# A change to a kernel

A Trainium2 kernel in Tile. Each change is traced through the code before it is run; then its result is given, and at the end why.

## The inputs

From the reference program:

~~~python
D_MODEL = 1024
BATCH = 1
SEQ = 512
DEPTH = 1
DEC_BATCH = 8
DEC_SEQ = 4
PAST_LEN = 4096
PAGE_SIZE = 128
N_META = 16
N_HEADS = 8
QK_NOPE_DIM = 64
QK_ROPE_DIM = 32
V_HEAD_DIM = 64
Q_RANK = 256
KV_RANK = 256
CONV_CH = 512
CONV_WIDTH = 31
D_FF = 2816
ROPE_THETA = 10000.0
EPS = 1e-6
Q_BLOCK = 128
ATTN_WIDTH = N_HEADS * V_HEAD_DIM
MIX_WIDTH = ATTN_WIDTH + CONV_CH
Q_HEAD_DIM = QK_NOPE_DIM + QK_ROPE_DIM
IN_COLS = Q_RANK + KV_RANK + QK_ROPE_DIM + 2 * CONV_CH
SOFTMAX_SCALE = Q_HEAD_DIM ** -0.5
kernel_name = "hybrid_mla_conformer_conv_step"
_first_inputs = setup_inputs
_narrow_inputs = setup_inputs
~~~

The reference program's inputs, by name, type and shape:

~~~text
x_prompt: float32 [1, 512, 1024]
x_sample: float32 [8, 4, 1024]
cache_kv_latent: float32 [1, 320, 128, 256]
cache_k_rope: float32 [1, 320, 128, 32]
state_conv: float32 [1, 8, 30, 512]
page_table: int32 [8, 32]
meta_tokens: float32 [16, 1024]
ffn1_norm: float32 [1, 1024]
ffn1_w_gate: float32 [1, 1024, 2816]
ffn1_w_up: float32 [1, 1024, 2816]
ffn1_w_down: float32 [1, 2816, 1024]
mix_norm: float32 [1, 1024]
w_in: float32 [1, 1024, 1568]
q_norm: float32 [1, 256]
w_uq: float32 [1, 256, 768]
kv_norm: float32 [1, 256]
w_uk: float32 [1, 256, 8, 64]
w_uv: float32 [1, 256, 8, 64]
conv_w: float32 [1, 31, 512]
conv_b: float32 [1, 512]
conv_ln_g: float32 [1, 512]
conv_ln_b: float32 [1, 512]
attn_grp_norm: float32 [1, 512]
conv_grp_norm: float32 [1, 512]
w_out: float32 [1, 1024, 1024]
ffn2_norm: float32 [1, 1024]
ffn2_w_gate: float32 [1, 1024, 2816]
ffn2_w_up: float32 [1, 1024, 2816]
ffn2_w_down: float32 [1, 2816, 1024]
final_norm: float32 [1024]
~~~

## The kernel

This version passes the check below. Parts that the changes do not touch are left out, as marked.

~~~python
from contextlib import ExitStack
import concourse.bass as bass
import concourse.tile as tile
from concourse import mybir
from concourse._compat import with_exitstack
F32 = mybir.dt.float32
F32R = mybir.dt.float32r
I32 = mybir.dt.int32
AF = mybir.ActivationFunctionType
ALU = mybir.AluOpType
AX = mybir.AxisListType
D = 1024
KD = 8
FF = 2816
NF = 22
GROUPS = (8, 7, 7)
PLAIN1 = 5
PLAIN = 4
NP = 528
NS = 32
T = NP + NS
# ... lines 22 to 24 left out
NQ = T - META
HQ = NQ // 2
S0 = NQ - NS
H = 8
QT = 128
# ... lines 30 to 32 left out
NPOOL = 320
NEG = -1.0e30
# ... lines 35 to 41 stand in the diff
SC_LAT = 4.41
PT_LAT = 0.82
US_LAT = 4.96
UP_LAT = 0.5
# ... lines 46 to 55 stand in the diff
LAST_W = 30
STEPS = "q0k1plr23ue4567"
PLAN = [c for c in STEPS if c not in "pe"]
QS_LAT = 1.23
QN_LAT = 2.12
# ... lines 61 to 68 stand in the diff
C_SMASK = C_MASK + 128
C_END = C_SMASK + 64
# ... lines 71 to 77 left out
P_FIN = 36
P_CB = 44
# ... lines 80 to 115 left out
):
# ... lines 117 to 119 left out
    arena = ctx.enter_context(tc.tile_pool(name="arena", bufs=8))
    tmp = ctx.enter_context(tc.tile_pool(name="tmp", bufs=8))
    wpool = ctx.enter_context(tc.tile_pool(name="wpool", bufs=3))
    small = ctx.enter_context(tc.tile_pool(name="small", bufs=2))
    dram = ctx.enter_context(tc.tile_pool(name="dram", bufs=1, space=bass.MemoryType.DRAM))
    ps_s = ctx.enter_context(tc.tile_pool(name="ps_s", bufs=1, space=PS))
    slots = {"hq": 4, "x": 8, "y": 8, "z": 5, "w": 4, "g": 4}
    def U(tag, shape, dt=F32, name="u"):
        return arena.tile(shape, dt, tag=tag, bufs=slots[tag], name=name)
# ... lines 129 to 132 left out
    turn = [t for t in BANKS for _ in range(BANKS[t])]
    def MF():
        out = []
        for _ in range(2):
            turn.append(turn.pop(0))
            out.append(ps_s.tile([128, 512], F32, tag=turn[-1], bufs=BANKS[turn[-1]], name="mm"))
        return out
    def halves(fn, dst, ps, *srcs, r=slice(0, 128), n=HQ):
        for a in range(2):
            c = slice(a * n, a * n + n)
            last = fn(dst[:, c], ps[a][r, 0:n], *(x[:, c] for x in srcs))
        return last.ins
    def SS(shape, name="ss", who="mm"):
        return ps_s.tile(shape, F32, tag=BANK_OF[who], bufs=BANKS[BANK_OF[who]], name=name)
    def v_mul(o, i, x):
        return nc.vector.tensor_tensor(out=o, in0=i, in1=x, op=ALU.mult)
    def s_copy(o, i):
        return nc.scalar.activation(out=o, in_=i, func=AF.Copy)
# ... lines 151 to 160 left out
    pr_sb = const.tile([128, 64], I32, name="pr_sb")
    ln_sb = const.tile([128, 1], I32, name="ln_sb")
# ... lines 163 to 180 stand in the diff
                      "u": [(w_uq_t[0], 1024), (w_uq_t[1], 1024)]}.get(c) or [(w_in_t[4 + int(c, 16)], 1024)]:
            add_w(ap, n)
    add_w(w_uk_t, 1024)
# ... lines 184 to 190 stand in the diff
            subs.append((i, c0, min(512, n - c0)))
        if n == 0:
            for m in range(7):
                subs.append((i, m, 0))
    first_sub = {}
    for j, (i, c0, n) in enumerate(subs):
        first_sub.setdefault(i, j)
    raws, splits = {}, {}
    st = {"dma": 0, "split": 0, "use": 0}
    def w_dma(upto):
        while st["dma"] < min(upto, len(subs)):
            i, c0, n = subs[st["dma"]]
            if n == 0:
# ... lines 204 to 210 stand in the diff
                continue
            t = wpool.tile([128, n], F32, tag="wr", bufs=3, name="wr")
            nc.sync.dma_start(out=t, in_=stream[i][0][:, c0:c0 + n])
            raws[st["dma"]] = t
            dma_free[0] = max(dma_free[0], clock[0]) + n * WEIGHT_TIME
            st["dma"] += 1
    def w_split(upto):
        while st["split"] < min(upto, len(subs)):
            j = st["split"]
            n = subs[j][2]
            w_dma(j + 1)
            if n == 0:
                splits[j] = seven(*subs[j][0:2])
                st["split"] += 1
                w_dma(j + 8)
                continue
            raw = raws.pop(j)
# ... lines 228 to 237 stand in the diff
        w = {0: a11, 4: a11, 5: a12, 6: a22}[m] if m in (0, 4, 5, 6) else raws[i, "s"]
# ... lines 239 to 252 stand in the diff
            raws.pop((i, "a"))
        return hi, lo
    class Weights:
        def __init__(self):
            self.i = st["use"]
            self.j = first_sub[self.i]
            st["use"] += 1
        def at(self, c, n=128):
            j = self.j + c // 512
            c %= 512
            w_split(j + 1)
            hi, lo = splits[j]
            return hi[:, c:c + n], lo[:, c:c + n]
        def product(self, m):
            w_split(self.j + m + 1)
            return splits[self.j + m]
        def spent(self, m):
            splits.pop(self.j + m)
            w_split(self.j + m + 4)
        def done(self, c):
            j = self.j + c // 512
            splits.pop(j)
            w_split(j + 4)
    def mm3(ps, wh, wl, xh, xl, n, first, last, m=128):
# ... lines 277 to 286 left out
    class Ev:
# ... lines 288 to 290 left out
        def set(self, val=None, after=0.0):
            self.at = clock[0] + after
            self.val = val
# ... lines 294 to 296 left out
    class Sleep:
        def __init__(self, us):
            self.us = us
# ... lines 300 to 306 left out
    def run():
        while procs:
# ... lines 309 to 321 left out
            if not ready:
                assert nxt is not None, "processes wait for each other"
# ... lines 324 to 327 left out
            try:
                y = next(p[4])
# ... lines 330 to 334 left out
            elif isinstance(y, Sleep):
                p[2] = clock[0] + y.us
            else:
                clock[0] += y
# ... lines 339 to 344 stand in the diff
            for j in range(4):
                nc.tensor.matmul(
                    out=p1[32 * j:32 * j + 32, :], lhsT=ones_c[:, 0:32], rhs=ssum[:, t0 + q * j:t0 + q * j + q],
# ... lines 348 to 351 left out
        r0, r1, rx = (r[:, i] for i in range(3))
        if times != 1.0:
            newton3(p1, r0, r1, rx, scale, times)
        else:
            newton(p1, r0, r1, scale)
        nc.vector.tensor_copy(out=r1.bitcast(F32R), in_=r0)
# ... lines 358 to 360 left out
    def newton3(p1, r0, r1, rx, scale=1.0, times=1.0):
# ... lines 362 to 365 left out
        nc.vector.tensor_scalar(out=r0.bitcast(I32), in0=i, scalar1=-1.0, scalar2=1597463007.0, op0=ALU.mult, op1=ALU.add)
        for n in range(3):
            f = times if n == 2 else 1.0
            nc.vector.tensor_tensor(out=r1, in0=x, in1=r0, op=ALU.mult)
            nc.vector.scalar_tensor_tensor(out=r1, in0=r1, scalar=-0.5 * f, in1=r0, op0=ALU.mult, op1=ALU.mult)
            nc.vector.scalar_tensor_tensor(out=r0, in0=r1, scalar=1.5 * f, in1=r0, op0=ALU.add, op1=ALU.mult)
    def newton(p1, r0, r1, scale=1.0):
        nc.scalar.activation(out=r0, in_=p1, func=AF.Sqrt, scale=scale, bias=epsb[:, 0:1])
        nc.vector.reciprocal(out=r0, in_=r0)
        nc.vector.scalar_tensor_tensor(out=r1, in0=p1, scalar=EPS / scale, in1=r0, op0=ALU.add, op1=ALU.mult)
        nc.vector.scalar_tensor_tensor(out=r1, in0=r1, scalar=-0.5 * scale, in1=r0, op0=ALU.mult, op1=ALU.mult)
        nc.vector.scalar_tensor_tensor(out=r0, in0=r1, scalar=1.5, in1=r0, op0=ALU.add, op1=ALU.mult)
    def warm(n):
# ... lines 379 to 389 stand in the diff
            else:
                nc.vector.tensor_copy(out=rb[:, q * j:q * j + q], in_=p2)
    def rsqrt_proc(get_ssum, oi, ev, n=NQ, site=0, scale=1.0, times=1.0):
        q = n // 4
        r0 = rsqrt(get_ssum(), oi, q, 0, site, scale, times)
# ... lines 395 to 401 stand in the diff
        ev = Ev()
        def norm():
            yield Sleep(us)
# ... lines 405 to 424 stand in the diff
        return hs[k // 2][:, k % 2]
    class Split:
        def __init__(self, gain, n):
            self.g = gain
            self.n = n
            self.x = [None] * KD
            self.ssum = None
            self.ev = None
# ... lines 433 to 447 stand in the diff
        def __init__(self, ev, most=2):
            self.ev = ev
            self.most = most
            self.q = []
        def add(self, fn):
            self.q.append(fn)
            self.flush()
# ... lines 455 to 469 left out
    def late(inst):
        tc.add_manual_dep(inst.ins, (anchors.pop(0) if len(anchors) > 1 else anchors[0]).name, mybir.DependencyInfo(
            mybir.DependencyClass.Sync, mybir.DependencyReason.DATA), reason="not before the mixers come near")
        return inst
    class Combos:
        def __init__(self, xs):
            self.xs = xs
            self.n = xs.n // 2
# ... lines 478 to 487 stand in the diff
        def steps(self):
            n = self.n
            for k in range(4):
                x, sums = {}, self.sums[k]
                def norm(i, k=k, x=x):
                    x[i] = Tm([128, 2 * n], "xn")
                    nc.vector.scalar_tensor_tensor(out=x[i], in0=hk(k + 4 * i), scalar=col(self.xs.g + k + 4 * i),
                                                   in1=self.xs.ev.val, op0=ALU.mult, op1=ALU.mult)
                def add(i, j, a, b, op=ALU.subtract, x=x, sums=sums):
                    if i not in sums:
                        sums[i] = Tm([128, 2, n], "xt")
                    nc.vector.tensor_tensor(out=sums[i][:, j], in0=a(), in1=b(), op=op)
                def b(i, j, x=x):
                    return lambda: x[i][:, j * n:j * n + n]
                def t(i, j, sums=sums):
                    return lambda: sums[i][:, j]
                yield lambda: norm(0)
                yield lambda: self.split(k, ["b11"], x[0][:, 0:n], "g")
                yield lambda: norm(1)
                yield lambda: (add(0, 0, b(0, 1), b(0, 0)), add(0, 1, b(1, 1), t(0, 0)))
                yield lambda: self.split(k, ["t1", "t2"], sums[0].rearrange("p a b -> p (a b)"), "z" if k < 2 else self.tag)
                yield lambda: (add(1, 0, b(1, 1), b(0, 1)), add(1, 1, b(1, 0), t(0, 1)))
                yield lambda: (self.split(k, ["b21", "b22"], x[1], "z" if k < 2 else self.tag), x.clear(), sums.pop(0))
# ... lines 511 to 518 stand in the diff
        def mm(m, ps, name, first):
            wh, wl = w.product(m)
            for k in range(4):
                xh, xl = cb.at[name, k]
                c = slice(128 * k, 128 * k + 128)
                for j, (w_, x) in enumerate(((wh, xh), (wh, xl), (wl, xh))):
                    nc.tensor.matmul(out=ps, lhsT=w_[:, c], rhs=x, start=first and k == 0 and j == 0, stop=k == 3 and j == 2,
# ... lines 526 to 533 stand in the diff
            return s
        def add(out, a, b):
            nc.vector.tensor_tensor(out=out, in0=a, in1=b, op=ALU.add)
        b1, b2, b3 = bank(), bank(), bank()
        g = Tm([128, 2 * n], "gu")
        yield from mm(0, b1, "b11", True)
        s1 = snap(b1)
        yield from mm(1, b2, "t1", True)
        s5 = snap(b2)
        yield from mm(2, b1, "t2", False)
        u2 = snap(b1)
        yield from mm(3, b2, "b22", False)
        add(g[:, n:], b2, u2)
        u2 = None
        yield from mm(4, b1, "t3", False)
        add(b2, b1, s5)
        s5 = None
        yield from mm(5, b3, "b21", True)
# ... lines 552 to 554 left out
        yield from mm(6, b1, "t4", False)
        hv = Tm([128, 2 * n], "hv")
        for a, ps in ((0, b1), (1, b2)):
            c = slice(a * n, a * n + n)
# ... lines 559 to 572 stand in the diff
                f_all += 1
# ... lines 574 to 580 stand in the diff
                pair = [MF()]
                for kh in range(2):
                    for j in range(2):
                        if len(pair) == j:
                            yield from ev.room()
                            pair.append(MF())
                        for k in range(4 * kh, 4 * kh + 4):
                            mm3(pair[j], *w.at(1024 * kh + 512 * j + 128 * (k % 4)), xs.x[k][:, 0], xs.x[k][:, 1], n,
                                k == 0, k == KD - 1)
                            yield 0.715
                            ev.flush()
                            if plain < NF and xs.ev.ready:
# ... lines 593 to 605 stand in the diff
                        if j == 0:
                            last_silu[0] = nc.scalar.activation(out=t, in_=t, func=AF.Silu)
                        gu.append(t)
                    x = U("y", [128, 2, 2 * n], F32R, "hid")
# ... lines 610 to 616 stand in the diff
            if gi == len(GROUPS) - 1:
                xs.x = cb = None
                table = nc.scalar.activation(out=S1("first"), in_=epsb, func=AF.Sqrt)
                tc.add_manual_dep(table.ins, last_silu[0].ins.name, mybir.DependencyInfo(
                    mybir.DependencyClass.NoSync, mybir.DependencyReason.DATA), reason="not before the last table is done with")
            for d in range(KD):
                if tail is not None and gi == len(GROUPS) - 1:
                    if d == 0:
                        ends = tail.load(128 * nf)
                    elif d == KD - 2:
                        yield from tail.run(ends, hid)
# ... lines 628 to 635 left out
                last = halves(lambda o, i, x: nc.vector.scalar_tensor_tensor(
# ... lines 637 to 641 left out
    def proj(src, m=128, t0=0):
        w = Weights()
        ps = MM()
# ... lines 645 to 651 left out
    def latent_tile(src, ev, c, j, t0=0):
        yield from ev.room()
        ps = yield from proj(src, 128, t0)
        ev.add(lambda: halves(v_mul, c[:, j], ps, src.ev.val[:, t0:T], n=(T - t0) // 2))
        yield 0.715
    def latent_finish(c, gain, done):
# ... lines 658 to 663 left out
        hi = U("z", [128, 2, n], F32R, "lh")
        lo = U("z", [128, 2, n], F32R, "ll")
# ... lines 666 to 681 left out
    def conv_half(src, ev, j):
        yield from ev.room()
        ps = yield from proj(src)
        def evict():
            z = Tm(name="z")
            if j == 1:
                halves(v_mul, z, ps, src.ev.val, n=H2)
                nc.scalar.activation(out=z, in_=z, func=AF.Tanh, scale=0.5)
            else:
                halves(lambda o, i, x: nc.vector.scalar_tensor_tensor(out=o, in0=i, scalar=0.5, in1=x, op0=ALU.mult, op1=ALU.mult),
                       z, ps, src.ev.val, n=H2)
            zs.append(z)
# ... lines 694 to 700 left out
        late(nc.sync.dma_start(out=seg[:, :, 0:CW - 1], in_=state_t[:, ct]))
# ... lines 702 to 717 left out
    def split(a, eng, tag):
        o = U(tag, [128, 2, NQ], F32R, "mix")
        nc.scalar.activation(out=o[:, 0], in_=a, func=AF.Copy)
        eng.tensor_tensor(out=o[:, 1], in0=a, in1=o[:, 0].bitcast(F32), op=ALU.subtract)
        return o[:, 0], o[:, 1]
    def conv_proc():
        last_tap = None
        for ct in range(4):
            yield conv_in[ct]
            if ct % 2 == 0:
                acc2[ct // 2] = U("z", [128, 2, NQ], F32, "acc")
# ... lines 729 to 731 left out
            asm = a[:, S0:NQ].rearrange("p (b s) -> p b s", b=8)
            taps = par[:, P_CWT + ct * CW:P_CWT + (ct + 1) * CW]
            for b in range(0, 8, 4):
# ... lines 735 to 737 left out
                nc.gpsimd.tensor_tensor(out=t, in0=x, in1=taps.unsqueeze(1).unsqueeze(1).to_broadcast([128, 4, 4, CW]),
                                        op=ALU.mult)
# ... lines 740 to 757 stand in the diff
    def conv_sum(ct):
        if ct == 1:
            csum[0] = U("g", [128, NQ], F32, "cs")
            nc.gpsimd.tensor_tensor(out=csum[0], in0=acc(0), in1=acc(1), op=ALU.add)
        elif ct > 1:
            nc.gpsimd.tensor_tensor(out=csum[0], in0=csum[0], in1=acc(ct), op=ALU.add)
# ... lines 764 to 770 stand in the diff
                nc.vector.tensor_tensor(out=a, in0=a, in1=mu, op=ALU.subtract)
            yield 0.48
            yield Sleep(1.5)
        csum[0] = None
        s = [square(acc(ct)) for ct in range(4)]
        yield Sleep(CN_LAT)
        ev = Ev()
        yield from rsqrt_proc(lambda: s, 2, ev, site=4)
        s = []
        yield Sleep(1.0)
        for ct in range(4):
            a = acc(ct)
            nc.vector.scalar_tensor_tensor(out=a, in0=a, scalar=col(P_LG + ct), in1=ev.val, op0=ALU.mult, op1=ALU.mult)
# ... lines 784 to 794 left out
        for ct in range(4):
# ... lines 796 to 815 left out
    def load_chunk(i, after=None):
# ... lines 817 to 820 left out
        tiles = [U("w" if i % 3 == 0 and i <= LAST_W else "y", [128, 2, 512], F32, "page") for _ in range(4)]
        for pg in range(2):
            last = nc.gpsimd.indirect_dma_start(
# ... lines 824 to 834 left out
            for b in range(4):
                last_page[0] = nc.sync.dma_start(out=tiles[b][:, pg], in_=pool_c[bass.ds(vals[b], 1)].rearrange("o p c -> p (o c)")).ins
                if after is not None and pg == 0:
                    tc.add_manual_dep(last_page[0], after.name, mybir.DependencyInfo(mybir.DependencyClass.Sync, mybir.DependencyReason.DATA), reason="slots")
# ... lines 839 to 860 left out
        rope, tiles, _ = chunks[i]
        ps = SS([128, 2, 128], "sc", "sa")
# ... lines 863 to 880 left out
        _, tiles, _ = chunks.pop(i)
# ... lines 882 to 897 left out
        ps = SS([128, NS], "sn", "sa")
# ... lines 899 to 921 left out
        ps = SS([128, 2, 128], "ot", "sa")
# ... lines 923 to 989 left out
    at = [None, None]
# ... lines 991 to 1034 left out
    def unit_scores(i, qp, p, t):
# ... lines 1036 to 1038 left out
        for o in range(2):
# ... lines 1040 to 1049 left out
            pr = Tm([QT, NP], "pr")
# ... lines 1051 to 1070 left out
        ps = SS([128, 2, QT], "pt0", "pr")
        nc.tensor.transpose(out=ps[:, 1], in_=rl.rearrange("p o c -> p (o c)"), identity=ident)
        pt0 = ps[0:32 + META, 0]
        for o, pr in enumerate(prs):
# ... lines 1075 to 1077 left out
        for pr in prs:
# ... lines 1079 to 1094 left out
        ps = SS([128, QT], "po", "pr")
# ... lines 1096 to 1101 left out
    def prompt_worker(i, qp, units, done):
# ... lines 1103 to 1114 left out
        done.set(None, 0.6)
    hscr = dram.tile([128, KD, NQ], F32, name="hscr")
    def main():
        xs = Split(P_F1, T)
        for k in range(KD):
            if k % 2 == 0:
                hs[k // 2] = U("hq", [128, 2, T], F32, "h")
            nc.sync.dma_start(out=hk(k), in_=x_t[:, k, :])
            if k < 3:
                w_dma(k + 1)
        w_split(2)
# ... lines 1126 to 1132 stand in the diff
                late(nc.sync.dma_start(out=cst, in_=consts))
                late(nc.sync.dma_start(out=pg_sb, in_=pages))
                late(nc.sync.dma_start(out=pr_sb, in_=pages_rep))
                late(nc.sync.dma_start(out=ln_sb, in_=lane))
# ... lines 1137 to 1141 left out
            nc.sync.dma_start(out=hscr[:, d, :], in_=hk(d)[:, META:T])
# ... lines 1143 to 1147 left out
        late(nc.sync.dma_start(out=cosT, in_=rope_t[:, 0]))
        late(nc.sync.dma_start(out=sinT, in_=rope_t[:, 1]))
# ... lines 1150 to 1166 left out
        def sample_latent(c):
            a = Tm([128, 6, NS], "sl")
            sq, x, r0, r1 = a[:, 0:2], a[:, 2:4], a[:, 4], a[:, 5]
# ... lines 1170 to 1182 left out
            for h in (1, 0):
# ... lines 1184 to 1187 left out
                if h == 1:
# ... lines 1189 to 1191 left out
                    for b_ in range(4):
                        for i in range(4):
                            eng = nc.vector if (4 * b_ + i) % 16 < QSPLIT else nc.gpsimd
                            src = [q[32 * i:32 * i + 32, c:c + 2].rearrange("p j (g b s) -> p b g j s", g=2, b=4)[:, b_] for c in (8, 10)]
# ... lines 1196 to 1238 left out
        def prompt_queries():
# ... lines 1240 to 1261 left out
            for j in range(2):
# ... lines 1263 to 1269 left out
                for i in range(4):
                    hd = 4 * j + i
                    r0 = slice(32 * i, 32 * i + 32)
                    dst = qp[hd // 2][64:96, 0] if hd % 2 == 0 else qp[hd // 2][32:64, 1]
                    nc.gpsimd.tensor_tensor(out=dst, in0=t1[r0], in1=t2[r0], op=ALU.add)
# ... lines 1275 to 1277 left out
        def latents_end():
            yield from ev.drain()
            spawn(latent_finish(lat["c"], P_KV, c_ev), 0)
# ... lines 1281 to 1286 stand in the diff
            ps = SS([32, 256], "cn")
            for kk in range(2):
# ... lines 1289 to 1292 left out
            new_ev.set()
        spawn(conv_proc(), 0)
        steps = {"q": queries,  "p": prompt_latent, "k": lambda: latents(0), "l": lambda: latents(1), "r": rotary,
                 "u": prompt_queries, "e": latents_end}
        for c in STEPS:
            if c in steps:
# ... lines 1299 to 1354 left out
        class Tail:
            def load(self, n):
                raw = [U("x", [128, n], F32, "er") for _ in range(2)]
# ... lines 1358 to 1360 left out
                for i in range(2):
                    hi, lo = U("x", [128, n], F32R, "eh"), U("x", [128, n], F32R, "el")
# ... lines 1363 to 1366 left out
            def run(self, ends, hid):
# ... lines 1368 to 1372 left out
                steps = [self.norm(a, ps[a], hg[a]) for a in range(2)]
                nf = len(hid)
                for a in range(2):
                    for i in range(2):
# ... lines 1377 to 1387 left out
                        sq = Tm([128, HQ], "sq")
# ... lines 1389 to 1394 left out
            def norm(self, a, ps, hg):
                c = slice(a * HQ, a * HQ + HQ)
                r0 = rsqrt([fin.ssum[:, c]] + self.sq[2 * a:2 * a + 2], 0, HQ // 4)
                yield
                rb = Tm([128, HQ], "rb")
# ... lines 1400 to 1404 left out
                for k in range(2, KD):
                    if k % 2 == 0:
                        y = Tm([128, 2, HQ], "y")
                    if k == 6 and a == 1:
                        nc.gpsimd.tensor_tensor(out=y[:, 0], in0=hg[:, 2], in1=rb, op=ALU.mult)
                        yield
                        continue
                    ins = nc.vector.scalar_tensor_tensor(out=y[:, k % 2], in0=hk(k)[:, c], scalar=col(P_FIN + k), in1=rb,
                                                         op0=ALU.mult, op1=ALU.mult)
                    if a == 0 and k >= 4:
                        tc.add_manual_dep(ins.ins, last_rsqrt[0].ins.name, mybir.DependencyInfo(
                            mybir.DependencyClass.NoSync, mybir.DependencyReason.DATA), reason="the last norm comes first")
                    if k % 2 == 1:
                        nc.sync.dma_start(out=y_t[:, k - 1:k + 1, c], in_=y)
# ... lines 1419 to 1425 stand in the diff
    nc.sync.dma_start(out=par, in_=params)
    nc.vector.tensor_scalar(out=unit, in0=ones_c, scalar1=512.0, scalar2=None, op0=ALU.mult)
# ... lines 1428 to 1433 left out
_OUT_SHAPES = [(128, KD, NQ), (128, 2, T), (32, T), (128, 4, CW - 1), (128, 4, 8, CW - 1)]
# ... lines 1435 to 1452 left out
def _layout(inputs):
# ... lines 1454 to 1467 left out
    for n in ("1", "2"):
        gu = np.stack([a[f"ffn{n}_w_gate"][0], a[f"ffn{n}_w_up"][0]])
        gu = gu.reshape(2, KD, 128, NF, 128).transpose(3, 0, 2, 1, 4)
        gu = gu.reshape(NF, 2, 128, 2, 512).transpose(0, 2, 3, 1, 4)
        out[f"f{n}_gu"] = gu.reshape(NF, 128, 2048)
        dn = a[f"ffn{n}_w_down"][0].reshape(NF, 128, KD, 128).transpose(2, 1, 0, 3)
# ... lines 1474 to 1476 left out
    order = [w_in[:, 0:128], w_in[:, 128:256], w_in[:, 256:384], w_in[:, 384:512]]
    for ct in range(4):
        order += [w_in[:, 544 + 128 * ct:672 + 128 * ct], w_in[:, 1056 + 128 * ct:1184 + 128 * ct]]
    out["w_in_t"] = np.stack([rows(w, KD).reshape(128, KD * 128) for w in order])
    wr = w_in[:, 512:544]
# ... lines 1482 to 1493 left out
    ct = c.transpose(0, 2, 1).reshape(NPOOL, 2, 128, 128).transpose(0, 2, 1, 3).reshape(NPOOL, 128, 256)
# ... lines 1495 to 1505 left out
def kernel(**inputs):
# ... lines 1507 to 1512 left out
    for name in _INS:
        arrays[f"in_{name}"] = laid[name]
        args.append(nc.dram_tensor(f"in_{name}", laid[name].shape, mybir.dt.from_np(laid[name].dtype), kind="ExternalInput").ap())
    for i, shape in enumerate(_OUT_SHAPES):
        args.append(nc.dram_tensor(f"out_{i}", shape, F32, kind="ExternalOutput").ap())
# ... lines 1518 to 1530 left out
~~~

## The check

Each version is built for the chip and then run in the instruction-level simulator with its race detector on. The run must end, and the outputs must be finite and agree with the reference within bounds. A version can fail by a data race, a semaphore race, a deadlock, NaN or inf, wrong values, a read of memory that it has not written, or a refusal by the build. The simulator fills memory that was never written with NaN and refuses most reads of bytes that still belong to an earlier tile. Tile gives a tile its slot at its first write; tiles of one tag take their slots in the order in which the code first writes them, while other ready work may be reordered; a deadlock over slots is found when the kernel is built.

## Change 1, to the kernel above

~~~diff
--- before.py
+++ after.py
@@ -35,7 +35,7 @@
 PAD = CW - 1 - META
 SEG = PAD + NP
 GL = SEG + 8 * (CW - 1 + 4)
-NORM0 = 12.5
+NORM0 = 15.5
 NORM_LAT = 2.2
 RS_LAT = 4.05
 LAT_LAT = 1.5
@@ -46,10 +46,11 @@
 CS_LAT = 1.73
 CN_LAT = 8.16
 AN_LAT = 3.71
-TAP_PACE = 0.75
+TAP_PACE = 1.05
+CN_WAIT = 8.0
 PAGE_TIME = 6.62
 AHEAD = 3
-NEW_AT = 9
+NEW_AT = 12
 WORKERS = 2
 PAGE_LAT = 2.04
 WEIGHT_TIME = 0.0
@@ -61,8 +62,8 @@
 QL_LAT = 0.96
 QB_LAT = 1.7
 QSPLIT = 10
-BANKS = dict(mm=4, sa=2, nr=2)
-BANK_OF = dict(mm="mm", nr="nr", sa="sa", pr="mm")
+BANKS = dict(mm=4, sa=2, nr=1, cv=1)
+BANK_OF = dict(mm="mm", nr="nr", sa="sa", pr="mm", cv="cv")
 ENDS = [0, 0, 0, 1, 0, 0, 0, 0, 1, 1, 1, 1, 1, 1, 1, 1]
 C_ID = 0
 C_MASK = C_ID + 128
@@ -163,18 +164,31 @@
     ident = cst[:, C_ID:C_ID + 128]
     def col(c):
         return par[:, c:c + 1]
+    def behind(ins, *others):
+        for o in others:
+            if o is not None:
+                tc.add_manual_dep(ins.ins, o.ins.name, mybir.DependencyInfo(
+                    mybir.DependencyClass.NoSync, mybir.DependencyReason.DATA), reason="the order in which the products need them")
+        return ins
     stream = []
+    first_new = set()
+    prepared = set()
     def add_w(ap, n):
         stream.append((ap, n))
-    def add_ffn(gu, dn, apart=0, plain=NF):
+    def add_ffn(gu, dn, apart=0, plain=NF, skip=0):
         f0 = 0
         for nf in GROUPS:
             for f in range(f0, f0 + nf):
+                if f == plain:
+                    first_new.add(len(stream))
+                if skip <= f < plain < NF:
+                    prepared.add(len(stream))
                 add_w(gu[f], 2048 if f < plain else 0)
             for d in range(KD - (apart if f0 + nf == NF else 0)):
                 add_w(dn[d, :, 128 * f0:128 * (f0 + nf)], 128 * nf)
             f0 += nf
-    add_ffn(f1_gu, f1_d, 0, PLAIN1)
+    add_ffn(f1_gu, f1_d, 0, PLAIN1, 2)
+    mixers = [len(stream)]
     for c in PLAN:
         for ap, n in {"q": [(w_in_t[0], 1024), (w_in_t[1], 1024)],
                       "k": [(w_in_t[2], 1024)], "l": [(w_in_t[3], 1024)], "r": [(w_r_t, 512)],
@@ -184,7 +198,8 @@
     add_w(w_uv_t, 1024)
     for d, e in [(d, 1) for d in range(KD)] + [(d, 0) for d in range(KD)]:
         add_w(w_out_t[d, :, 512 * e:512 * e + 512], 512)
-    add_ffn(f2_gu, f2_d, 2, PLAIN)
+    mixers = range(mixers[0], len(stream))
+    add_ffn(f2_gu, f2_d, 2, PLAIN, 2)
     subs = []
     for i, (ap, n) in enumerate(stream):
         for c0 in range(0, n, 512):
@@ -204,7 +219,7 @@
                 if c0 == 0:
                     raws[i, "a"] = []
                     for kh in range(2):
-                        t = U("x", [128, 2, 512], F32, "ra")
+                        t = U("y" if i in first_new else "x", [128, 2, 512], F32, "ra")
                         nc.sync.dma_start(out=t, in_=stream[i][0][:, 1024 * kh:1024 * kh + 1024])
                         raws[i, "a"].append(t)
                 st["dma"] += 1
@@ -228,10 +243,11 @@
             hi = wpool.tile([128, n], F32R, tag="wh", bufs=3, name="wh")
             lo = wpool.tile([128, n], F32R, tag="wl", bufs=3, name="wl")
             nc.scalar.activation(out=hi, in_=raw, func=AF.Copy)
-            nc.gpsimd.tensor_tensor(out=lo, in0=raw, in1=hi.bitcast(F32), op=ALU.subtract)
+            eng = nc.vector if subs[j][0] in prepared else nc.gpsimd
+            eng.tensor_tensor(out=lo, in0=raw, in1=hi.bitcast(F32), op=ALU.subtract)
             splits[j] = (hi, lo)
             st["split"] += 1
-            w_dma(j + 4)
+            w_dma(j + (3 if subs[j][0] in mixers else 4))
     def seven(i, m):
         a = raws[i, "a"]
         (a11, a21), (a12, a22) = [[t[:, j] for j in range(2)] for t in a]
@@ -239,14 +255,18 @@
         hi = wpool.tile([128, 512], F32R, tag="wh", bufs=3, name="wh")
         lo = wpool.tile([128, 512], F32R, tag="wl", bufs=3, name="wl")
         nc.scalar.activation(out=hi, in_=w, func=AF.Copy)
-        nc.vector.tensor_tensor(out=lo, in0=w, in1=hi.bitcast(F32), op=ALU.subtract)
+        ordered = i in first_new or (i - 1 in first_new and m == 0)
+        ins = nc.vector.tensor_tensor(out=lo, in0=w, in1=hi.bitcast(F32), op=ALU.subtract)
+        if ordered:
+            last_sum[0] = behind(ins, last_sum[0])
         if m == 0:
-            raws[i, "s"] = U("x", [128, 512], F32, "ws")
+            raws[i, "s"] = U("y" if i in first_new else "x", [128, 512], F32, "ws")
         if m < 4:
             t = raws[i, "s"]
             out, x, y, op = [(t, a21, a22, ALU.add), (t, t, a11, ALU.subtract), (t, a12, t, ALU.subtract),
                              (a11, a11, a21, ALU.subtract)][m]
-            nc.vector.tensor_tensor(out=out, in0=x, in1=y, op=op)
+            ins = nc.vector.tensor_tensor(out=out, in0=x, in1=y, op=op)
+            last_sum[0] = behind(ins, last_sum[0]) if ordered else ins
         if m == 3:
             raws.pop((i, "s"))
         if m == 6:
@@ -339,6 +359,7 @@
                 p[2] = clock[0]
     last_rsqrt = [None]
     last_silu = [None]
+    last_sum = [None]
     def rsqrt(ssums, oi, q, t0=0, site=0, scale=1.0, times=1.0):
         p1 = SS([128, q], "p1", "nr")
         for i, ssum in enumerate(ssums):
@@ -379,11 +400,11 @@
         ps = SS([128, 128], "warm")
         for _ in range(n):
             nc.tensor.matmul(out=ps, lhsT=ones_c, rhs=ones_c, start=True, stop=True)
-    def spread(rb, r0):
+    def spread(rb, r0, site=0):
         q = r0.shape[-1]
         for j in range(4):
             r = slice(32 * j, 32 * j + 2)
-            p2 = SS([128, q], "p2", "nr")
+            p2 = SS([128, q], "p2", "nr" if site in (2, 3) else ("cv", "sa", "sa", "nr")[j] if site in (1, 6, 7) else ("cv", "nr")[j % 2])
             nc.tensor.matmul(out=p2, lhsT=unit[r], rhs=r0[r], start=True, stop=True, tile_position=(32 * j, 0))
             if j % 2 == 0:
                 nc.scalar.activation(out=rb[:, q * j:q * j + q], in_=p2, func=AF.Copy)
@@ -395,7 +416,7 @@
         yield 0.3
         yield Sleep(RS_LAT)
         rb = tmp.tile([128, n], F32, tag="rb", bufs=2, name="rb")
-        spread(rb, r0)
+        spread(rb, r0, site)
         yield 0.95
         ev.set(rb)
     def rsqrt_after(us, get_ssum, oi, n, site):
@@ -405,20 +426,14 @@
             yield from rsqrt_proc(get_ssum, oi, ev, n, site)
         spawn(norm(), 0)
         return ev
-    def square(part, after=None, pool=False):
+    def square(part, after=None):
         sq = Tm([128, part.shape[-1]], "sq")
-        if pool:
-            ins = nc.gpsimd.tensor_tensor(out=sq, in0=part, in1=part, op=ALU.mult)
-        else:
-            ins = nc.scalar.activation(out=sq, in_=part, func=AF.Square)
-        if after is not None:
-            tc.add_manual_dep(ins.ins, after.ins.name, mybir.DependencyInfo(
-                mybir.DependencyClass.NoSync, mybir.DependencyReason.DATA), reason="the products wait for less")
+        behind(nc.scalar.activation(out=sq, in_=part, func=AF.Square), after)
         return sq
-    def accumulate(s, part, after=None, pool=False):
-        sq = square(part, after, pool)
+    def accumulate(s, part, after=None, lo=None):
+        sq = square(part, after)
         if s is not None:
-            nc.vector.tensor_tensor(out=sq, in0=s, in1=sq, op=ALU.add)
+            behind(nc.vector.tensor_tensor(out=sq, in0=s, in1=sq, op=ALU.add), lo)
         return sq
     hs = [None] * 4
     def hk(k):
@@ -433,15 +448,15 @@
         def feed(self, k, square=True):
             xk = U("x", [128, 2, self.n], F32R, "xs")
             fed = nc.scalar.activation(out=xk[:, 0], in_=hk(k), func=AF.Copy, scale=col(self.g + k))
-            nc.vector.scalar_tensor_tensor(
+            self.lo = nc.vector.scalar_tensor_tensor(
                 out=xk[:, 1], in0=hk(k), scalar=col(self.g + k), in1=xk[:, 0].bitcast(F32), op0=ALU.mult, op1=ALU.subtract
             )
             self.x[k] = xk
             if square:
                 self.square(k)
             return fed
-        def square(self, k, after=None, pool=False):
-            self.ssum = accumulate(self.ssum, hk(k), after, pool)
+        def square(self, k, after=None):
+            self.ssum = accumulate(self.ssum, hk(k), after, self.lo if after is not None else None)
             if k == KD - 1 and self.g != P_FIN:
                 self.ev = rsqrt_after(NORM0 if self.g == P_F1 else NORM_LAT, lambda: [self.ssum], 0, self.n, {P_F1: 0, P_MIX: 1, P_F2: 7}[self.g])
     class Evict:
@@ -478,10 +493,10 @@
             self.tag = "w" if xs.n == T else "hq"
             self.at = {}
             self.sums = [{} for _ in range(4)]
-        def split(self, k, names, src, tag):
+        def split(self, k, names, src, tag, after=None):
             t = U(tag, [128, 2, src.shape[-1]], F32R, "xc")
             nc.scalar.activation(out=t[:, 0], in_=src, func=AF.Copy)
-            nc.vector.tensor_tensor(out=t[:, 1], in0=src, in1=t[:, 0].bitcast(F32), op=ALU.subtract)
+            behind(nc.vector.tensor_tensor(out=t[:, 1], in0=src, in1=t[:, 0].bitcast(F32), op=ALU.subtract), after)
             for i, name in enumerate(names):
                 c = slice(i * self.n, i * self.n + self.n)
                 self.at[name, k] = t[:, 0, c], t[:, 1, c]
@@ -511,8 +526,8 @@
                 if k == 0:
                     yield lambda: self.last(0, "z")
         def last(self, k, tag="x"):
-            self.split(k, ["t3", "t4"], self.sums[k].pop(1).rearrange("p a b -> p (a b)"), tag)
-    def seven_unit(w, cb, n, hid, late):
+            self.split(k, ["t3", "t4"], self.sums[k].pop(1).rearrange("p a b -> p (a b)"), tag, last_sum[0])
+    def seven_unit(w, cb, n, hid):
         def bank():
             turn.append(turn.pop(0))
             return ps_s.tile([128, n], F32, tag=turn[-1], bufs=BANKS[turn[-1]], name="mm")
@@ -526,8 +541,6 @@
                                      skip_group_check=True)
                 yield 0.376
             w.spent(m)
-            if late:
-                cb.last(late.pop(0))
         def snap(src):
             s = Tm([128, n], "sn")
             nc.scalar.activation(out=s, in_=src, func=AF.Copy)
@@ -559,14 +572,15 @@
             nc.vector.tensor_tensor(out=hv[:, c], in0=g[:, c], in1=ps, op=ALU.mult)
         x = U("y", [128, 2, 2 * n], F32R, "hid")
         nc.scalar.activation(out=x[:, 0], in_=hv, func=AF.Copy)
-        nc.vector.tensor_tensor(out=x[:, 1], in0=hv, in1=x[:, 0].bitcast(F32), op=ALU.subtract)
+        behind(nc.vector.tensor_tensor(out=x[:, 1], in0=hv, in1=x[:, 0].bitcast(F32), op=ALU.subtract), last_sum[0])
         hid.append(x)
     def ffn(xs, hook, tail=None, plain=NF):
         ev = Evict(xs.ev, 1)
         n = xs.n // 2
         cb = steps = None
-        late = [1, 2, 3]
         f_all = 0
+        while turn[0] != "mm" or turn[-1] == "mm":
+            turn.append(turn.pop(0))
         for gi, nf in enumerate(GROUPS):
             hid = []
             for f in range(nf):
@@ -574,7 +588,7 @@
                 if f_all > plain:
                     yield from ev.drain()
                     xs.x = None
-                    yield from seven_unit(Weights(), cb, n, hid, late)
+                    yield from seven_unit(Weights(), cb, n, hid)
                     continue
                 gu = []
                 w = Weights()
@@ -593,13 +607,15 @@
                                 if cb is None:
                                     cb = Combos(xs)
                                     steps = cb.steps()
-                                if (step := next(steps, None)) is not None:
+                                if k % 3 < 2 and (step := next(steps, None)) is not None:
                                     step()
+                                if f_all == plain and kh == 1 and j == 0 and k > 4:
+                                    cb.last(k - 4, "x")
                         w.done(1024 * kh + 512 * j)
                     if f_all == plain:
                         for k in range(4 * kh, 4 * kh + 4):
                             xs.x[k] = None
-                def evict(pair=pair, gu=gu):
+                def evict(pair=pair, gu=gu, w=w):
                     for j in range(2):
                         t = Tm([128, 2 * n], "gu")
                         halves(v_mul, t, pair[j], xs.ev.val, n=n)
@@ -610,7 +626,8 @@
                     hv = Tm([128, 2 * n], "hv")
                     nc.vector.tensor_tensor(out=hv, in0=gu[0], in1=gu[1], op=ALU.mult)
                     nc.scalar.activation(out=x[:, 0], in_=hv, func=AF.Copy)
-                    nc.gpsimd.tensor_tensor(out=x[:, 1], in0=hv, in1=x[:, 0].bitcast(F32), op=ALU.subtract)
+                    eng = nc.vector if w.i in prepared else nc.gpsimd
+                    eng.tensor_tensor(out=x[:, 1], in0=hv, in1=x[:, 0].bitcast(F32), op=ALU.subtract)
                     hid.append(x)
                 ev.add(evict)
             yield from ev.drain()
@@ -740,18 +757,21 @@
                 nc.vector.tensor_reduce(out=asm[:, b:b + 4], in_=t, op=ALU.add, axis=AX.X)
                 t = None
             nc.vector.tensor_scalar(out=a[:, S0:NQ], in0=a[:, S0:NQ], scalar1=col(P_CB + ct), scalar2=None, op0=ALU.add)
+            ps = SS([128, S0], "cacc", "cv")
             for tp in range(CW):
                 w = col(P_CWT + ct * CW + tp)
                 if tp == 0:
-                    first_tap = nc.vector.tensor_scalar(out=a[:, 0:S0], in0=g[:, 0:S0], scalar1=w, scalar2=col(P_CB + ct),
+                    first_tap = nc.vector.tensor_scalar(out=ps, in0=g[:, 0:S0], scalar1=w, scalar2=col(P_CB + ct),
                                                         op0=ALU.mult, op1=ALU.add)
                     if last_tap is not None:
                         tc.add_manual_dep(first_tap.ins, last_tap.ins.name, mybir.DependencyInfo(
                             mybir.DependencyClass.NoSync, mybir.DependencyReason.DATA), reason="one channel block at a time")
                 else:
-                    last_tap = nc.vector.scalar_tensor_tensor(out=a[:, 0:S0], in0=g[:, tp:S0 + tp], scalar=w, in1=a[:, 0:S0],
+                    last_tap = nc.vector.scalar_tensor_tensor(out=ps, in0=g[:, tp:S0 + tp], scalar=w, in1=ps,
                                                    op0=ALU.mult, op1=ALU.add)
                 yield Sleep(TAP_PACE)
+            nc.scalar.activation(out=a[:, 0:S0], in_=ps, func=AF.Copy)
+            ps = None
             glu[ct] = None
             conv_sum(ct)
         spawn(conv_tail(), 0)
@@ -764,7 +784,7 @@
     def conv_tail():
         yield Sleep(CS_LAT)
         for a_ in range(2):
-            mu = SS([128, HQ], "mu", "nr")
+            mu = SS([128, HQ], "mu", ("nr", "cv")[a_])
             nc.tensor.matmul(out=mu, lhsT=ones_c, rhs=csum[0][:, a_ * HQ:a_ * HQ + HQ], start=True, stop=True)
             for ct in range(4):
                 a = acc(ct)[:, a_ * HQ:a_ * HQ + HQ]
@@ -1126,7 +1146,7 @@
         fed = [xs.feed(k, False) for k in range(KD)]
         w_split(3)
         for k in range(KD):
-            xs.square(k, fed[min(k + 2, KD - 1)], k % 2 == 0)
+            xs.square(k, fed[KD - 1])
         mix = Split(P_MIX, T)
         def feed_mix(d):
             if d == 0:
@@ -1281,6 +1301,7 @@
             spawn(latents_out(), 0)
         def latents_out():
             yield c_ev
+            yield Sleep(CN_WAIT)
             cc = lat.pop("c")
             for j in range(2):
                 nc.sync.dma_start(out=kv_t[:, j], in_=cc[:, j])
@@ -1419,7 +1440,7 @@
                     yield
         yield from ffn(f2, fin.square, Tail(), PLAIN)
     nc.vector.memset(ones_c, 1.0 / 512)
-    warm(12)
+    warm(14)
     nc.vector.memset(epsb, EPS)
     first = S1("first")
     nc.scalar.activation(out=first, in_=epsb, func=AF.Sqrt)
~~~

### Trace

1. The diff, in order.
 - NORM0 becomes 15.5, TAP_PACE 1.05, CN_WAIT is new: paces of the build-time clock; NEW_AT becomes 12.
 - BANKS: `nr` goes from 2 to 1 and a tag `cv` gets 1.
 - `behind`, `first_new`, `prepared`, `mixers`: NoSync edges and stream index sets.
 - `w_dma`, `w_split`, `seven`: `ra`/`ws` of the first new unit move from tag `x` to `y`; some `lo` go to Vector; the raw look-ahead is 3 in the mixers.
 - `spread`: p2 tags by site.
 - `square`/`accumulate`: no pool form; `self.lo` is new.
 - `Combos.last` moves from `seven_unit` to the last plain unit; steps run only for `k % 3 < 2`; `turn` is rotated at the start of `ffn`.
 - The convolution accumulates in PSUM `cv`; `mu` uses `nr` and `cv`.
 - `latents_out` sleeps; `warm(14)`.

2. Bank count. 4+2+1+1 = 8, the whole of PSUM. `turn` is rebuilt as mm×4, sa×2, nr, cv. The `while` stops when turn[0] is mm and turn[-1] is not; the cyclic list always has that position, so it ends.

3. Convolution operands. `ps = SS([128, S0], "cacc", "cv")`: with META 16, T = 560, NQ = 544, S0 = 512 fp32, exactly 2048 bytes, one bank. Tap 0 is a tensor_scalar from SBUF `g` into PSUM fp32. Taps 1 to 30 read `g[:, tp:S0+tp]` from SBUF and `ps`, writing `ps`. The Trainium skill (PSUM) allows VectorE one tensor input from PSUM and 4-byte writes, and pointer scalars do not count. Both hold. Tap 0 writes all 512 columns, so tap 1 reads no NaN. `nc.scalar.activation(out=a[:, 0:S0], in_=ps, ...)` fills the columns before `conv_sum(ct)` reads them; columns 512 to 543 come from `asm` as before. Tile's tracked dependencies order copy and sum. Legal and written.

4. Can the single `cv` bank lock up? Each block holds it for 31 taps, whose inputs are `g` and `par`. A spread that asks for `cv` meanwhile merely waits for taps that need nothing from it. Sites 2 and 3 use `nr` alone. Site 1 belongs to the mixers' norm, which precedes the `glu` inputs in data. Which sites the left-out lines use elsewhere is not printed. No cycle follows.

5. Is `mu` still bound when site 4 spreads into `cv`? `conv_tail` does not clear it, and `cv` has one buffer. Does p2 at j = 0 wait for a name that dies later? A release depends on the accessors of the tile, here one matmul and four subtracts; all of those precede the squares feeding p2. So the release can run without p2. In the unchanged code `ra` tiles are likewise written at a point where eight `xs` names still live, which fits that reading. Closed.

6. Single `nr`. p1 is read by `newton` before r0 exists, and p2 needs r0, so p1 frees before p2 is written. In sites 2 and 3 each p2 rebinds before the next matmul, and its copy does not depend on the next. Sequential, no cycle.

7. FFN banks against the norm that evicts them. Does a product pair hold nr or cv while its eviction needs `xs.ev.val`? Unit 0 takes mm×4. Unit 1, j = 0 takes sa, sa; j = 1 calls `ev.room()` with most = 1. A unit costs 32 × 0.715 = 22.9. Site 0 spreads after 15.5+0.3+4.05 = 19.9, inside unit 0. Site 7, which uses sa, spreads after 2.2+0.3+4.05 = 6.6, also inside unit 0, before unit 1 takes sa. So p2 comes ahead of the product tiles in tag order. Closed.

8. Combos steps. There are 8+7+7+7 = 29. `sums[k]` index 1 arises at steps 6, 14, 21 and 28. Each unit runs 4 × 3 = 12 steps (k = 0,1,3 and 4,6,7). `cb.last(k - 4, "x")` fires at k = 5, 6, 7 in kh = 1, j = 0 of the last plain unit, after 7, 8 and 9 steps of that unit. Step 28 then needs 19 steps before. In ffn1 the norm is ready near the end of unit 0, so units 1 to 3 give 36; in ffn2 units 1 and 2 give 24, plus part of unit 0. All 29 are used up before, so no KeyError, and last(0) was step 8. All four t3/t4 exist before `mm(4, ...)`.

9. Tag `y`. ffn1, first new unit f = 5: hid 0 to 4 plus two `ra` and one `ws` make 8 of 8; ffn2: 4+3 = 7. `ws` is popped at m = 3 and `ra` at m = 6; hid 5 is written after product 6, whose operands were split from them. It therefore gets a freed slot.

10. Tag `x`. Call J the first sub of the last plain unit; new unit m = 0 is J+4. `w.done` for J+1 splits J+4 and calls `w_dma(J + 12)`, which fetches the next unit's two `ra`. xs 8 are live, so these wait for xs[0..3], last read in kh = 0. Then last 1 to 3 need three: 4 + 2 + 3 = 9 against 8. Is that a deadlock? The third waits for xs[4], whose last reader is j = 1, k = 4. That matmul needs sub J+3, split already by `done` of J, and PSUM reserved by `room`; it does not need t3/t4. So the slot frees. Steady state: 3 lasts + 2 + 1 + the next 2 = 8, and the next `ws` follows the pop at m = 3. Fits.

11. New edges. Each `behind` target was traced earlier: `last_sum` (Vector), `self.lo` of k = 7 (Vector), `fed[7]` (Scalar). Each joins instructions of one engine and points backward, so no edge cycle forms. In `last`, `last_sum` is the sum of m = 0 or later of the first new unit, whose `ra` sits in `y` and does not wait for `x`; no cycle with step 10. At ffn2 an older target is finished. Data ordering remains Tile's.

12. Weight look-ahead. `w_dma(j + 3)` leaves j+1 and j+2 raw, within 3 buffers; wh/wl use is unchanged. `lo` on Vector reads SBUF and writes float32r, as `seven` already does. The m algebra in `seven` is untouched.

13. Removed `pool` arguments: the printed callers, including `fed[KD - 1]`, match the new signatures; left-out callers are not visible. CN_WAIT postpones the readers of `cc`, and `new_ev` follows. NEW_AT is used only in unprinted lines.

14. Weighing. No fault follows from the printed lines. The riskiest access is the third `last` tile in tag `x`, closed by its slot coming from xs[4] after a matmul that does not need it; next is `cv` shared by the taps and p2, closed by the taps' independence. The forecast is a pass, with some doubt over unprinted users of the tags.

Verdict before the run: it passes the check (chance of passing: 74 in 100).

### Result

The version passed the check. It also gave the right result on a Trainium2 chip.

## Why change 1 passed

A near version deadlocked:

~~~text
DeadlockException: Deadlock detected!
Tile ra_11035 (needed by I-11036, InstDMACopy from kernel.py::208) is waiting for a slot of tag 'x' of pool 'arena' (bufs=8); all of that tag's slots are held by xs_10280, xs_10319, xs_10359, xs_10399, xs_10439, xs_10479, xs_10519, xs_10559.
Tile p2_10662 (needed by I-10663, InstMatmult from kernel.py::387) is waiting for a slot of tag 'cv' of pool 'ps_s' (bufs=1); all of that tag's slots are held by mm_10565.
[cut]
~~~

From that version to this one (the hunks that bear on the fault; 20 others are left out):

~~~diff
--- before.py
+++ after.py
@@ -205,5 +220,5 @@
                     raws[i, "a"] = []
                     for kh in range(2):
-                        t = U("x", [128, 2, 512], F32, "ra")
+                        t = U("y" if i in first_new else "x", [128, 2, 512], F32, "ra")
                         nc.sync.dma_start(out=t, in_=stream[i][0][:, 1024 * kh:1024 * kh + 1024])
                         raws[i, "a"].append(t)
@@ -384,5 +405,5 @@
         for j in range(4):
             r = slice(32 * j, 32 * j + 2)
-            p2 = SS([128, q], "p2", "nr" if site in (2, 3) or j % 2 else "cv")
+            p2 = SS([128, q], "p2", "nr" if site in (2, 3) else ("cv", "sa", "sa", "nr")[j] if site in (1, 6, 7) else ("cv", "nr")[j % 2])
             nc.tensor.matmul(out=p2, lhsT=unit[r], rhs=r0[r], start=True, stop=True, tile_position=(32 * j, 0))
             if j % 2 == 0:
@@ -566,6 +579,7 @@
         n = xs.n // 2
         cb = steps = None
-        late = [1, 2, 3]
         f_all = 0
+        while turn[0] != "mm" or turn[-1] == "mm":
+            turn.append(turn.pop(0))
         for gi, nf in enumerate(GROUPS):
             hid = []
~~~

The easiest break is a product pair sitting in the single `cv` bank while the norm that evicts it still has to write its `p2` there. The gate and up products of a plain unit are read only by an eviction that multiplies by `xs.ev.val`; `spread` must write that value through `p2`.

The near version shows the cycle: "Tile p2_10662" waits for `cv`, which is held by `mm_10565`. By its number that tile comes just after the eighth `xs` (`xs_10559`), so it is likely a tile of the first products of an `ffn`, likely the second (site 7). There `ffn` took whatever came next in `turn`, so `cv` could fall to the first unit. The `ra` line is likely the consequence: all eight `x` slots are held by `xs` tiles whose products are stuck.

Here `while turn[0] != "mm" or turn[-1] == "mm":` makes unit 0 take the four `mm` banks. `cv` comes only in unit 1, j = 1, behind `ev.room()`. The site 7 tags become `("cv", "sa", "sa", "nr")[j]`; `sa` is taken by unit 1, j = 0, by which time the norm has been emitted. The first new unit's `ra` also left tag `x`. The slot rule is the one stated under the check.

The trace in hindsight. The forecast was right. Step 7 decided it: it asked whether a product pair holds `nr` or `cv` against its own norm, and its answer stands, but its cost of a unit is false. The loops over `kh`, `j` and `k` reach `yield 0.715` 2 × 2 × 4 = 16 times, so a unit costs 11.44, not 22.9. Site 7, at 2.2 + 0.3 + 4.05 = 6.55, is still inside unit 0. Site 0, at 15.5 + 0.3 + 4.05 = 19.85, is not. It is safe because its tags are `cv` and `nr`, which the products first take in unit 1, j = 1, behind `ev.room()`. Step 8 is false for the same reason where it has the norm of ffn1 ready near the end of unit 0; units 2 and 3 alone still give 24 steps against the 19 needed. Its "Unit 0 takes mm×4" rests on the `while` line, whose stopping position step 2 gives.

Step 6 is false in "p1 is read by `newton` before r0 exists": `newton` reads `p1` again with `in1=r0`; its conclusion stands. Step 14 ranks the third `last` tile and the taps first and omits the products in `cv`.

The pass settles the doubts of steps 4 and 14 about unprinted tag users. Step 3 took META as 16 from the inputs.

To carry over. When a bank tag is both in the product rotation and used by the norm those products wait for, work out which bank the first unit of each later loop gets, not only whether the bank total fits.
